# A change to a kernel

A Trainium2 kernel in raw Bass. Each change is traced through the code before it is run; then its result is given, and at the end why.

## The inputs

From the reference program:

~~~python
D_MODEL = 1024
BATCH = 1
SEQ = 1024
DEPTH = 1
HEAD_DIM = 64
A_HEADS = 8
B_HEADS = 8
IDX_HEADS = 8
IDX_DIM = 64
DILATED_PATTERNS = ((128, 1), (512, 4), (2048, 16))
TOPK_MAX = 256
D_A = A_HEADS * HEAD_DIM
D_B = B_HEADS * HEAD_DIM
D_FF = ((8 * D_MODEL + 767) // 768) * 256
ROPE_THETA = 10000.0
RMS_EPS = 1e-6
BLOCK = 128
ATTN_SCALE = HEAD_DIM ** -0.5
IDX_SCALE = (IDX_DIM ** -0.5) * (IDX_HEADS ** -0.5)
IN_SPLITS = (D_A, D_A, D_A, D_B, HEAD_DIM, HEAD_DIM, IDX_HEADS * IDX_DIM, IDX_DIM, IDX_HEADS, D_MODEL, D_MODEL)
IN_OFFSETS = tuple(int(o) for o in np.cumsum(IN_SPLITS)[:-1])
D_IN = int(sum(IN_SPLITS))
MLA_HEADS = 4
MLA_NOPE = 128
MLA_ROPE = 64
MLA_V = 128
Q_LORA = D_MODEL // 4
KV_LORA = D_MODEL // 8
MLA_QK = MLA_NOPE + MLA_ROPE
MLA_WIDTH = MLA_HEADS * MLA_V
DIFF_HEADS = 4
DIFF_D = 64
DIFF_V = 2 * DIFF_D
DIFF_QK_WIDTH = DIFF_HEADS * 2 * DIFF_D
DIFF_WIDTH = DIFF_HEADS * DIFF_V
MIX_WIDTH = MLA_WIDTH + DIFF_WIDTH
D_FF_2 = 4 * D_MODEL
def setup_inputs(seed=0):
    out = dict(first_inputs(seed))
    for name, value in second_inputs(seed + 1).items():
        if name != "x":
            out[name + "_2"] = value
    return out
def setup_inputs(seed=0):
    import zlib
    import numpy as np
    out = dict(_drawn_inputs(seed))
    spreads = {}
    factors = {'norm_mix': 4.861,
     'norm_ffn': 2.951,
     'attn_norm_w_2': 2.816,
     'q_a_norm_w_2': 8.0,
     'kv_a_norm_w_2': 8.0,
     'mla_q_norm_w_2': 8.0,
     'mla_k_norm_w_2': 8.0,
     'diff_q_norm_w_2': 5.674,
     'diff_k_norm_w_2': 6.226,
     'diff_out_norm_w_2': 41.178,
     'mlp_norm_w_2': 9.195}
    for name, (base, spread) in spreads.items():
        noise = np.random.default_rng([zlib.crc32(name.encode()), seed]).standard_normal(out[name].shape)
        drawn = base * np.exp(spread * noise) if base else spread * noise
        out[name] = __import__('jax').numpy.asarray(drawn.astype(out[name].dtype))
    for name, factor in factors.items():
        out[name] = (out[name] * factor).astype(out[name].dtype)
    return out
~~~

## The kernel

This version passes the check below. Parts that the changes do not touch are left out, as marked.

~~~python
from contextlib import ExitStack
import math
import numpy as np
import concourse.bass as bass
from concourse import mybir
F32 = mybir.dt.float32
F32R = mybir.dt.float32r
ACT = mybir.ActivationFunctionType
ALU = mybir.AluOpType
AX = mybir.AxisListType
P = 128
T = 1024
D = 1024
QT = T // P
DC = D // P
HALF = 512
CH = P * DC
HD = 64
TOPK = 256
D_FF = 2816
D_FF2 = 4096
EPS = 1e-6
ATTN_SCALE = HD ** -0.5
IDX_SCALE = (HD ** -0.5) * (8 ** -0.5)
MLA_QK = 192
MLA_SCALE = MLA_QK ** -0.5
LAM_INIT = 0.8 - 0.6 * math.exp(0.0)
MASKED = -1e30
UNREACHABLE = -3e38
TAKEN = -3.4e38
SPAN = 1920
QA, KA, VA, QB, KB, VB, QI, KI, WI, GA, GB = 0, 512, 1024, 1536, 2048, 2112, 2176, 2688, 2752, 2760, 3784
CQ, CKV, KR, DQ, DK, DV = 0, 256, 384, 448, 960, 1472
GAINS = {"mix": (0, 8), "ffn": (8, 8), "final": (16, 8), "attn2": (24, 8), "mlp2": (32, 8), "q_a": (40, 2),
# ... lines 35 to 57 left out
    def __init__(self, sem, known):
        self.sem, self.known, self.count = sem, known, 0
    def mark(self, *key, by=1):
        self.count += by
        self.known[key] = self.count
        return self.sem, by
    def at(self, *key):
        return self.sem, self.known.get(key, 1) if self.known is not None else 1
    def loop(self, *key, total):
        self.known[key] = self.count
        self.count += total
        return self.count - total
    def base(self, *key):
        return self.known.get(key, 0)
def emit(nc, known, a):
    ctx = ExitStack()
    with ctx:
        _emit(nc, ctx, known, a)
def _emit(nc, ctx, known, a):
    base0 = (nc.sbuf_base + 63) // 64 * 64
    def at(name, offset, shape, dt=F32):
        return nc.alloc_sbuf_tensor_at(name, shape, dt, offset=base0 + offset)
    K = 1024
    G1, G2, WB, M0, X0, R0 = 0, 64 * K, 128 * K, 152 * K, 152 * K + 7424, 184 * K + 7424
    g1h, g1l = at("g1_hi", G1, [P, DC, T], F32R), at("g1_lo", G1 + 32 * K, [P, DC, T], F32R)
# ... lines 83 to 88 left out
    ones = at("ones_sb", M0 + 4608, [P, P])
    blocks = at("blocks_sb", M0 + 5120, [P, P])
    causal = at("causal_sb", M0 + 5632, [P, P])
    gains = at("gains", M0 + 6144, [P, 58])
    eps_c = at("eps_c", M0 + 6400, [P, 1])
    lam_v = at("lam_v", M0 + 6464, [HD, 8])
    lam_e = at("lam_e", M0 + 6528, [P, 4])
    mn = at("mn", M0 + 6592, [P, 8])
# ... lines 97 to 100 left out
    tab = at("tab", M0 + 7104, [HD, 4])
# ... lines 102 to 117 left out
    acc_at = [sum(P * (j + 1) for j in range(i)) for i in range(QT + 1)]
    acc = at("idx_acc", G2 + 46 * K, [P, acc_at[QT]])
    xt = [at(f"xt{s}", G2 + 16 * K + 4 * K * s, [P, QT, P]) for s in range(DC)]
    xs = [at(f"xs{s}", G2 + 8 * K + 4 * K * s, [P, T]) for s in range(2)]
    gst_a = at("gst_a", X0 + 16 * K, [P, T])
    zb = at("rope_in", X0 + 20 * K, [P, T])
    gst_b = [at(f"gst_b{s}", R0 + 4 * K * s, [P, T]) for s in range(2)]
    abias = at("abias_sb", X0 + 24 * K, [P, T])
    vf = at("v_f", X0 + 28 * K, [P, T])
    oh = at("onehot_sb", G1, [HD, 2 * T])
    ohr = at("onehot_r", G1 + 8 * K, [HD, 2 * T], F32R)
    brow = [at(f"brow{s}", G1 + 16 * K + 8 * K * s, [P, 2 * T]) for s in range(2)]
    tabf, tabh = at("tab_full", G1 + 32 * K, [HD, P]), at("tab_hi", G1 + 33 * K, [HD, P], F32R)
    tabr = at("tab_parts", G1 + 34 * K, [HD, P], F32R)
    sgab = [at("sg_a", R0 + 8 * K, [P, T]), at("sg_b", R0 + 12 * K, [P, T])]
    ta, tb = at("t_a", R0, [P, T]), at("t_b", R0 + 4 * K, [P, T])
    NB = {"x": X0, "r": R0, "y": X0 + 16 * K}
# ... lines 135 to 150 left out
    sqr = [at(f"sqr{s}", G1 + 4 * K + 4 * K * s, [P, T]) for s in range(3)]
# ... lines 152 to 160 left out
    sqn = [at(f"sqn{s}", G1 + 16 * K + 4 * K * s, [P, T]) for s in range(2)]
# ... lines 162 to 166 left out
    big = [ctx.enter_context(nc.psum_tensor(f"big{s}", [P, T], F32)) for s in range(2)]
    tbank = [ctx.enter_context(nc.psum_tensor(f"tbank{s}", [P, HALF], F32)) for s in range(2)]
    obank = [ctx.enter_context(nc.psum_tensor(f"obank{s}", [P, HALF], F32)) for s in range(2)]
    def dram(name, shape):
        return nc.dram_tensor(name, shape, F32, kind="Internal").ap()
    x_spill = dram("x_spill", [DC, P, T])
    g_spill = dram("g_spill", [2 * DC, P, T])
    b_spill = dram("b_spill", [4, P * 2 * T])
    def sig(name):
        return Signal(ctx.enter_context(nc.semaphore(name)), known.setdefault(name, {}))
    w_in_dma = [sig(f"w_loaded{s}") for s in range(2)]
    s_whi, s_wlo = sig("w_hi_done"), sig("w_lo_done")
    s_big = sig("big_done")
    s_rel = sig("big_released")
    s_arel = sig("big_read_act")
    s_tb, s_te = sig("tbank_done"), sig("tbank_read")
    s_o, s_oe = sig("obank_done"), sig("obank_read")
    s_cst = [sig(f"const{n}") for n in range(4)]
    s_xl = [sig(f"x_loaded{s}") for s in range(DC)]
    s_sp = [sig(f"spilled{s}") for s in range(2)]
    s_bsp = [sig(f"bias_spilled{s}") for s in range(2)]
    s_bl = [sig(f"bias_loaded{s}") for s in range(2)]
    s_gsp = [sig(f"gate_spilled{s}") for s in range(2)]
# ... lines 190 to 193 left out
    s_nh, s_sq = sig("norm_hi"), sig("norm_square")
    s_nl = sig("norm_lo")
    s_ss = sig("squares_summed")
# ... lines 197 to 207 left out
    s_mm, s_msq = sig("max_prepared"), sig("head_squares")
# ... lines 209 to 212 left out
    def cols(w, c0, n=P, k0=0, kn=None):
        kn = w.shape[0] if kn is None else kn
        return w[k0:k0 + kn, c0:c0 + n].rearrange("(k p) m -> p k m", p=P)
    def raw(s, k, m, o=0):
        return w_raw[s][:, o:o + k * m].rearrange("p (k m) -> p k m", k=k)
    pieces = {}
    def std(name, w, c0, k0=0, kn=None):
        kn_ = w.shape[0] if kn is None else kn
        pieces[name] = lambda s: [(raw(s, kn_ // P, P), cols(w, c0, P, k0, kn_))]
    def mixed(name, w, parts):
        pieces[name] = lambda s: [(raw(s, DC, P)[:, :, m0:m0 + n], cols(w, c0, n)) for m0, c0, n in parts]
# ... lines 224 to 273 left out
    S = []
    add = lambda *x: S.append(x)
    for h in range(4):
        add("biasrow", h)
    add("lam")
    for j in range(DC):
        add("xin", j)
    add("rope", "qi0")
    add("ss", "mix")
    add("tables", "b1")
    add("rope", "qi1")
    add("kiwi")
    add("wi_t")
    add("idx", 0)
    add("rope", "qi2")
    add("idx", 1)
    add("rope", "qi3")
    add("idx", 2)
    add("lin", "va0")
    add("rope", "qa0")
    add("rope", "ka0")
    add("idx", 3)
# ... lines 296 to 299 left out
    def topk(us):
        n0 = len(rounds) - len(left)
        t = 0.0
        while left and t + cost(left[0][0]) / 2 < us:
            t += cost(left.pop(0)[0])
        n1 = len(rounds) - len(left)
        if n1 > n0:
            add("topk", n0, n1)
    def topk_until(tile):
        n0 = len(rounds) - len(left)
        while left and left[0][0] < tile:
            left.pop(0)
        n1 = len(rounds) - len(left)
        if n1 > n0:
            add("topk", n0, n1)
# ... lines 315 to 327 left out
            for f in filler.get(n, []):
                add(*f)
        return prev
    A_TOPK, B_TOPK, FILL_TOPK = 0.7, 1.5, 9.0
    add("v_t", "va0")
    carry = None
    gate = iter(range(16))
# ... lines 335 to 352 left out
    def mask_for(s):
        i = s[2]
        if i not in masked:
            masked.add(i)
            if i >= 2:
                topk_until(i + 1)
                add("mask", i)
# ... lines 360 to 402 left out
    mnorms = [(q, h) for h in range(4) for q in "qk"]
# ... lines 404 to 428 left out
    def chunk_of(stage, x):
        if stage in ("rope", "lin"):
            return x[0]
        if stage in ("kiwi", "kbvb", "uqr"):
            return stage
        if stage == "krope":
            return "kr"
        if stage == "gate":
            return f"ga{x[0]}" if x[0] < DC else f"gb{x[0] - DC}"
        if stage in ("up", "mh", "out"):
            return f"{stage}{x[0]}"
        return f"out2_{x[0]}" if stage == "out2" else None
# ... lines 441 to 444 left out
        elif stage in ("mlp1", "mlp2"):
# ... lines 446 to 449 left out
    W = {name: w for w, name in enumerate(order)}
    NW = len(order)
# ... lines 452 to 473 left out
    def keys(st, i):
        return P * (i + 1) if st["causal"] else T
    def tgroups(st):
        last = st["tiles"][1] if st["causal"] else QT - 1
        return [[k for k in (k0, k0 + 1) if k <= last] for k0 in range(0, last + 1, 2)]
# ... lines 479 to 500 left out
    def gst(j):
        return gst_b[j % 2] if j in gates_in_b else gst_a
    def nb_of(key):
        if key in ("q_a", "kv_a"):
            return nb["y"]
        if key == "attn2":
            return nb["f"]
        return nb["x" if key == "mix" else "r"]
    def ss_of(key):
        return sskv if key == "kv_a" else nb_of(key)["ss"]
    def root_of(key):
        return nb_of(key)["rt"]
    def r_of(key):
        return {"kv_a": rkv, "final": r_fin}.get(key, r_rep)
    def load_bias(sp, h):
        sp.wait_ge(*s_bsp[h % 2].at(h))
        rows = b_spill[h][127:127 + P * (2 * T - 1)].rearrange("(p m) -> p m", p=P)
        sp.dma_start(dbias[h % 2][:, :], rows[:, 0:SPAN]).then_inc(*s_bl[h % 2].mark(h, by=16))
    pair = {}
    block = ctx.enter_context(nc.Block())
    @block.tensor
    def _(pe):
        jobs = []
        tn, on, pn = [0], [0], [0]
        def take(key, by):
            n = len(jobs)
            if n >= 2:
                last, reader = jobs[n - 2]
                pe.wait_ge(*reader.at(*last))
            jobs.append((key, by))
            pair[key] = n % 2
            return big[n % 2]
        def passes(out, m, slot, terms):
            total = len(terms)
            for n, (col, hi, lo, ready) in enumerate(terms):
                if ready is not None:
                    pe.wait_ge(*ready)
                for q, (w, x) in enumerate(((w_hi, hi), (w_hi, lo), (w_lo, hi))):
                    for h in range(2):
                        ins = pe.matmul(out[0:m, HALF * h:HALF * h + HALF], w[slot][:, col:col + m],
                                        x[:, HALF * h:HALF * h + HALF], start=(n == 0 and q == 0),
                                        stop=(n == total - 1 and q == 2))
            return ins
        def weight_job(name, key, m, terms, by=s_rel, end=True):
            w = W[name]
            pe.wait_ge(s_wlo.sem, w + 1)
            out = take(key, by)
            passes(out, m, w % 2, terms).then_inc(*s_big.mark(*key))
            if end:
                s_big.known[("w", w)] = s_big.count
        def chunk_terms(xh, xl, n=DC, k0=0, ready=None, col=0):
            return [(col + P * k, xh[:, k0 + k, :], xl[:, k0 + k, :], ready(k) if ready else None) for k in range(n)]
        def full_product(key, by, terms):
            out = take(key, by)
            for h in range(2):
                for n, (w, x) in enumerate(terms):
                    ins = pe.matmul(out[:, HALF * h:HALF * h + HALF], w, x[:, HALF * h:HALF * h + HALF],
                                    start=n == 0, stop=n == len(terms) - 1)
            ins.then_inc(*s_big.mark(*key))
        def to_tokens(name, src, r0, m, ready, per_bank):
            pe.wait_ge(*ready)
            for b in range(QT // per_bank):
                if tn[0] >= 2:
                    pe.wait_ge(s_te.sem, tn[0] - 1)
                for q in range(per_bank):
                    i = per_bank * b + q
                    ins = pe.transpose(tbank[tn[0] % 2][:, m * q:m * q + m], src[r0:r0 + m, P * i:P * i + P],
                                       ident[r0:r0 + m, r0:r0 + m])
                ins.then_inc(*s_tb.mark("t", name, b))
                tn[0] += 1
        pe.wait_ge(*s_cst[0].at())
        pe.wait_ge(*s_mm.at("ones"))
        seen = set()
        def once(tag, *waits):
            if tag not in seen:
                seen.add(tag)
                for w in waits:
                    pe.wait_ge(*w)
        for stage, *x in S:
            if stage == "biasrow":
                h, = x
                pe.wait_ge(*s_mm.at("tabr", h))
                for q in range(2):
                    out = take(("br", h, q), s_rel)
                    for b in range(2):
                        ins = pe.matmul(out[:, HALF * b:HALF * b + HALF], tabr[:, :],
                                        ohr[:, T * q + HALF * b:T * q + HALF * b + HALF], start=True, stop=True)
                    ins.then_inc(*s_big.mark("br", h, q))
            elif stage == "lam":
                pe.wait_ge(*s_mm.at("lamp"))
                out = take(("lam",), s_arel)
                pe.matmul(out[:, 0:2], ones[0:HD, :], lam_v[:, 4:6], start=True, stop=True).then_inc(*s_big.mark("lam"))
            elif stage == "xin":
                j, = x
                pe.wait_ge(*s_xl[j].at("xin", j))
                out = take(("xin", j), s_rel)
                for i in range(QT):
                    ins = pe.transpose(out[:, P * i:P * i + P], xt[j][:, i, :], ident[:, :])
                ins.then_inc(*s_big.mark("xin", j))
            elif stage == "ss":
                key, = x
                n = {"q_a": 2, "kv_a": 1}.get(key, DC)
                pe.wait_ge(*s_ss.at(key, n - 1))
                full_product(("ss", key), s_rel if key == "attn2" else s_arel, [(ones[:, :], ss_of(key)[:, :])])
            elif stage in ("rope", "lin"):
# ... lines 606 to 766 left out
            elif stage == "dnorm":
                which, h = x
                pe.wait_ge(*s_msq.at(which, h))
                sq = nb["y"]["sq"][0 if which == "dq" else 1]
                full_product(("dnorm", which, h), s_arel, [(blocks[:, :], sq[:, :])])
            elif stage == "donorm":
                h, = x
                pe.wait_ge(*s_msq.at("do", h))
                full_product(("donorm", h), s_arel, [(ones[:, :], nb["y"]["ss"][:, :])])
            elif stage == "uqr":
# ... lines 777 to 785 left out
                weight_job(f"mh{h}", ("mh", h, "v"), P, kv(1))
            elif stage == "mn1":
                which, h = x
                pe.wait_ge(*s_msq.at(which, h))
                r = HD * (h % 2)
                n = mnorms.index((which, h))
                rope_sq = sqr[h // 2 if which == "q" else 2]
                out = take(("mn", which, h), s_arel)
                for b in range(2):
                    c = slice(HALF * b, HALF * b + HALF)
                    pe.matmul(out[:, c], ones[:, :], sqn[n % 2][:, c], start=True, stop=False)
                    ins = pe.matmul(out[:, c], ones[r:r + HD, :], rope_sq[r:r + HD, c], start=False, stop=True)
                ins.then_inc(*s_big.mark("mn", which, h))
            elif stage == "yout":
                j, = x
                pe.wait_ge(*s_rel.at("mlp2", j))
# ... lines 802 to 806 left out
    def _(act):
        tn, pn, rn = [0], [0], [0]
        pt_log = []
        def split(w):
            if w >= NW:
                return
            act.wait_ge(*w_in_dma[w % 2].at(w))
            if w >= 2:
                act.wait_ge(*s_big.at("w", w - 2))
            act.activation(w_hi[w % 2][:, :], w_raw[w % 2][:, :], ACT.Copy).then_inc(*s_whi.mark(w))
        def norm(key, j, xj, ready, gain, dest, free=(), scale=1.0):
            act.wait_ge(*ready)
            for f in free:
                act.wait_ge(*f)
            g = GAINS[gain][0] + j
            n = nb_of(key)
            if dest is not None:
                act.activation(dest, xj, ACT.Copy, scale=gains[:, g:g + 1]).then_inc(*s_nh.mark(key, j))
            if j >= 2:
                act.wait_ge(*s_ss.at(key, j - 2))
            act.activation(n["sq"][j % 2][:, :], xj, ACT.Square, scale=scale).then_inc(*s_sq.mark(key, j))
        def read_bank(key, dest, width, free=()):
            act.wait_ge(*s_tb.at(*key))
            for f in free:
                act.wait_ge(*f)
            src = tbank[tn[0] % 2][:, 0:width]
            if len(dest.shape) == 3:
                src = src.rearrange("p (i m) -> p i m", i=dest.shape[1])
            act.activation(dest, src, ACT.Copy).then_inc(*s_te.mark(*key))
            tn[0] += 1
        def root(key, mean, dest, free=(), final=None):
            final = dest if final is None else final
            if rt_log:
                act.wait_ge(*s_r.at(*rt_log[-1]))
            rt_log.append(key)
            act.wait_ge(*s_big.at(*key))
            for f in free:
                act.wait_ge(*f)
            act.activation(dest, big[pair[key]][:, :], ACT.Ln, scale=mean, bias=eps_c[:, :]).then_inc(*s_arel.mark(*key))
            act.wait_ge(*s_arel.at(*key))
            act.activation(final, dest, ACT.Exp, scale=-0.5).then_inc(*s_r.mark(*key))
        def exp_ln_tables():
            act.preload_act_table_set("natural_log_exp_and_others")
        swap_log, rt_log = [], []
        def take_out(key, rows):
            act.wait_ge(*s_big.at(*key))
            if swap_log:
                act.wait_ge(*s_swap.at(*swap_log[-1]))
                act.wait_ge(*(s_hn if swap_log[-1] in (("kiwi",), ("kbvb",)) else s_cos).at(*swap_log[-1]))
            act.activation(zb[0:rows, :], big[pair[key]][0:rows, :], ACT.Copy).then_inc(*s_arel.mark(*key))
            swap_log.append(key)
        exps = []
        def exp_next():
            if exps:
                key, p, c = exps.pop(0)
                act.wait_ge(*s_rel.at(*key))
                act.activation(p, p, ACT.Exp, scale=-1.0, bias=mn[:, c:c + 1], accum_out=sm[:, c:c + 1]).then_inc(*s_ex.mark(*key))
        act.wait_ge(*s_cst[1].at())
        act.wait_ge(*s_mm.at("ones"))
        split(0)
        for stage, *x in S:
# ... lines 868 to 874 left out
                take_out((x[0],), P)
            elif stage in ("kiwi", "kbvb"):
                take_out((stage,), HD + 8 if stage == "kiwi" else P)
            if stage == "lam":
                act.wait_ge(*s_big.at("lam"))
                act.activation(lam_e[:, 0:2], big[pair[("lam",)]][:, 0:2], ACT.Exp).then_inc(*s_arel.mark("lam"))
            elif stage == "xin":
                j, = x
                norm("mix", j, xs[j % 2][:, :], s_rel.at("xin", j), "mix", g1h[:, j, :],
                     [s_bsp[0].at(2), s_bsp[1].at(3)] if j == 0 else [])
            elif stage == "ss" and x[0] == "attn2":
                t, u = nb["r"]["sq"]
                act.wait_ge(*s_rel.at("ss", "attn2"))
                act.activation(u[:, :], t[:, :], ACT.Ln, scale=1 / D, bias=eps_c[:, :]).then_inc(*s_arel.mark("ln", "attn2"))
                act.wait_ge(*s_arel.at("ln", "attn2"))
                act.activation(u[:, :], u[:, :], ACT.Exp, scale=-0.5).then_inc(*s_r.mark("ss", "attn2"))
            elif stage == "ss":
                key, = x
# ... lines 893 to 1054 left out
    def _(dve):
        def step(ins, *key):
            ins.then_inc(*s_dv.mark(*key))
            dve.wait_ge(s_dv.sem, s_dv.count)
        rot_log = []
        on = [0]
        def rope(key, z, rows, ready):
            if rot_log:
                dve.wait_ge(*s_rot.at(*rot_log[-1]))
            dve.wait_ge(*ready)
            rot_log.append(key)
            dve.tensor_tensor(rot1[0:rows, :], z[0:rows, :], cosr[0:rows, :], ALU.mult).then_inc(*s_cos.mark(*key))
        def norm_lo(key, j, xj, gain, hi, lo):
            g = GAINS[gain][0] + j
            dve.wait_ge(*s_nh.at(key, j))
            dve.scalar_tensor_tensor(out=lo, in0=xj, scalar=gains[:, g:g + 1], in1=hi.bitcast(F32), op0=ALU.mult,
                                     op1=ALU.subtract).then_inc(*s_nl.mark(key, j))
        def scaled(key, dest, ps, r, *free):
            dve.wait_ge(*s_big.at(*key))
            for f in free:
                dve.wait_ge(*f)
            dve.tensor_tensor(dest, ps, r, ALU.mult).then_inc(*s_rel.mark(*key))
        dve.memset(ones[:, :], 1.0)
        dve.memset(eps_c[:, :], EPS).then_inc(*s_mm.mark("ones"))
        dve.wait_ge(*s_cst[0].at())
        dve.wait_ge(*s_cst[1].at())
        dve.wait_ge(*s_mm.at("ones"))
        g = GAINS["dout"][0]
        step(dve.tensor_scalar(gains[:, g:g + 1], gains[:, g:g + 1], 1.0 - LAM_INIT, None, ALU.mult), "gain")
        g, ga, gb = (GAINS[n][0] for n in ("both", "final", "attn2"))
        step(dve.tensor_tensor(gains[:, g:g + DC], gains[:, ga:ga + DC], gains[:, gb:gb + DC], ALU.mult), "gains")
        acc_seen = set()
        for stage, *x in S:
            if stage == "biasrow":
                h, = x
                if h:
                    dve.wait_ge(*s_big.at("br", h - 1, 1))
                else:
                    dve.tensor_copy(ohr[:, :], oh[:, :])
                step(dve.tensor_scalar(tabf[:, :], ones[0:HD, :], tab[:, h:h + 1], 1.0 / ATTN_SCALE, ALU.mult, ALU.mult), "tf", h)
                step(dve.tensor_copy(tabh[:, :], tabf[:, :]), "th", h)
                dve.tensor_copy(tabr[0:32, :], tabf[0:32, :])
                dve.tensor_tensor(tabr[32:HD, :], tabf[32:HD, :], tabh[32:HD, :].bitcast(F32),
                                  ALU.subtract).then_inc(*s_mm.mark("tabr", h))
                for q in range(2):
                    dve.wait_ge(*s_big.at("br", h, q))
                    if h >= 2 and q == 0:
                        dve.wait_ge(*s_bsp[h % 2].at(h - 2))
                    dve.tensor_copy(brow[h % 2][:, T * q:T * q + T], big[pair[("br", h, q)]][:, :]).then_inc(*s_rel.mark("br", h, q))
            elif stage == "lam":
                dve.tensor_tensor(lam_v[:, 4:6], lam_v[:, 0:4:2], lam_v[:, 1:4:2], ALU.mult).then_inc(*s_mm.mark("lamp"))
                dve.wait_ge(*s_arel.at("lam"))
                dve.scalar_tensor_tensor(out=lam_e[:, 2:3], in0=lam_e[:, 1:2], scalar=LAM_INIT, in1=lam_e[:, 0:1],
                                         op0=ALU.subtract, op1=ALU.subtract).then_inc(*s_fin.mark("lam"))
            elif stage == "xin":
                j, = x
                dve.wait_ge(*s_big.at("xin", j))
                if j >= 2:
                    dve.wait_ge(*s_sp[j % 2].at("xin", j - 2))
                    dve.wait_ge(*s_sq.at("mix", j - 2))
                    dve.wait_ge(*s_nl.at("mix", j - 2))
                dve.tensor_copy(xs[j % 2][:, :], big[pair[("xin", j)]][:, :]).then_inc(*s_rel.mark("xin", j))
                norm_lo("mix", j, xs[j % 2][:, :], "mix", g1h[:, j, :], g1l[:, j, :])
            elif stage == "ss":
                key, = x
                t, u = nb["r"]["sq"]
# ... lines 1121 to 1123 left out
                elif key == "attn2":
                    dve.wait_ge(*s_big.at("ss", key))
                    dve.tensor_tensor(t[:, :], big[pair[("ss", key)]][:, :], t[:, :], ALU.mult).then_inc(*s_rel.mark("ss", key))
                    dve.wait_ge(*s_r.at("ss", key))
                    step(dve.tensor_tensor(r_rep[:, :], r_fin[:, :], u[:, :], ALU.mult), "r of both")
# ... lines 1129 to 1374 left out
            elif stage == "x1":
                j, = x
                gcol = GAINS["final"][0] + j
                xj = xres[:, j, :]
                dve.wait_ge(*s_sq.at("attn2", j))
                dve.scalar_tensor_tensor(out=xj, in0=xj, scalar=gains[:, gcol:gcol + 1], in1=r_fin[:, :], op0=ALU.mult,
                                         op1=ALU.mult).then_inc(*s_hn.mark("x1", j))
# ... lines 1382 to 1391 left out
                gcol = GAINS[gain][0]
                dve.scalar_tensor_tensor(out=z, in0=z, scalar=gains[:, gcol:gcol + 1], in1=rt[:, :], op0=ALU.mult,
                                         op1=ALU.mult).then_inc(*s_hn.mark(*out))
            elif stage == "mn2":
                which, h = x
                r = HD * (h % 2)
                dve.wait_ge(*s_r.at("mn", which, h))
                z = (mqn if which == "q" else mkn)[h][:, :]
                g = GAINS[f"m{which}_n"][0]
# ... lines 1401 to 1406 left out
            elif stage == "yout":
                j, = x
                dve.wait_ge(*s_big.at("yout", j))
                if j >= 2:
                    dve.wait_ge(*s_out[j % 2].at(j - 2))
                dve.tensor_copy(yst[j % 2][:, :, :].rearrange("p i m -> p (i m)"), big[pair[("yout", j)]][:, :]).then_inc(*s_rel.mark("yout", j))
    @block.gpsimd
    def _(pool):
        def split(w):
            if w >= NW:
                return
            s = w % 2
            pool.wait_ge(s_whi.sem, w + 1)
            pool.tensor_tensor(w_lo[s][:, :], w_raw[s][:, :], w_hi[s][:, :].bitcast(F32), ALU.subtract).then_inc(*s_wlo.mark(w))
        def add_squares(key, j):
            n = nb_of(key)
            pool.wait_ge(*s_sq.at(key, j))
            sq = n["sq"][j % 2][:, :]
            if j == 0:
                ins = pool.tensor_copy(ss_of(key)[:, :], sq)
            else:
                pool.wait_ge(*s_ss.at(key, j - 1))
                ins = pool.tensor_tensor(ss_of(key)[:, :], ss_of(key)[:, :], sq, ALU.add)
            ins.then_inc(*s_ss.mark(key, j))
        def rope_add(key, dest, rows, free):
            pool.wait_ge(*s_swap.at(*key))
            pool.wait_ge(*s_cos.at(*key))
            pool.tensor_tensor(rot2[0:rows, :], rot2[0:rows, :], sinr[0:rows, :], ALU.mult).then_inc(*s_sin.mark(*key))
            pool.wait_ge(*s_sin.at(*key))
            for f in free:
                pool.wait_ge(*f)
            pool.tensor_tensor(dest[0:rows, :], rot1[0:rows, :], rot2[0:rows, :], ALU.add).then_inc(*s_rot.mark(*key))
        split(0)
        for stage, *x in S:
# ... lines 1441 to 1454 left out
            elif stage == "uqr":
                for pr in range(2):
                    rope_add(("uqr", pr), mqr[pr], P, [])
            elif stage == "up":
                j, = x
                pool.wait_ge(*s_mgh.at("m", j))
                pool.tensor_tensor(g1l[:, j, :], ta[:, :], g1h[:, j, :].bitcast(F32), ALU.subtract).then_inc(*s_mgl.mark("m", j))
            elif stage in ("out", "out2"):
                add_squares("ffn" if stage == "out" else "mlp2", x[0])
# ... lines 1464 to 1466 left out
            elif stage in ("mlp1", "mlp2"):
                one = stage == "mlp1"
                for gi, (f0, fn) in enumerate(groups1 if one else groups2):
# ... lines 1470 to 1501 left out
                    else:
                        s_wlo.count += DC
                        with pool.Fori(0, DC // 2, 1) as i:
                            for u in range(2):
                                sl = (w0 + u + 1) % 2
                                pool.wait_ge(s_whi.sem, i * 2 + (w1 + u + 2))
                                pool.tensor_tensor(w_lo[sl][:, :], w_raw[sl][:, :], w_hi[sl][:, :].bitcast(F32),
                                                   ALU.subtract).then_inc(s_wlo.sem, 1)
    @block.sync
    def _(sp):
        def load(w):
            if w >= NW:
                return
            if w >= 2:
                sp.wait_ge(s_wlo.sem, w - 1)
            w_in_dma[w % 2].known[("before", w)] = w_in_dma[w % 2].count
            for dst, src in pieces[order[w]](w % 2):
                sp.dma_start(dst, src).then_inc(*w_in_dma[w % 2].mark(w, by=16))
        def column(name, col, rows, src, n=1):
            sp.dma_start(gains[rows[0]:rows[1], col:col + n], src, allow_slow_non_contiguous=True).then_inc(*s_cst[1].mark(by=16))
        swap_log = []
        def swap(key, z, rows, ready):
            sp.wait_ge(*ready)
            if swap_log:
                sp.wait_ge(*s_rot.at(*swap_log[-1]))
            for b in range(0, rows, 32):
                e = b + 32 if b % HD == 0 else b - 32
                sp.dma_start(rot2[b:b + 32, :], z[e:e + 32, :]).then_inc(*s_swap.mark(*key, by=16))
            swap_log.append(key)
        def x_tile(j):
            sp.dma_start(xt[j][:, :, :], a["x"][0].rearrange("(i p) d -> p i d", p=P)[:, :, P * j:P * j + P]).then_inc(
                *s_xl[j].mark("xin", j, by=16))
        sp.dma_start(ident[:, :], a["ident"]).then_inc(*s_cst[0].mark(by=16))
        for r in (0, 32):
            sp.dma_start(oh[r:r + 32, :], a["onehot"]).then_inc(*s_cst[0].mark(by=16))
            sp.dma_start(tab[r:r + 32, :], a["rel_bias_2"]).then_inc(*s_cst[0].mark(by=16))
        for j in range(DC):
            x_tile(j)
        for n, v in enumerate(("lambda_q1_2", "lambda_k1_2", "lambda_q2_2", "lambda_k2_2")):
            sp.dma_start(lam_v[:, n:n + 1], a[v].rearrange("a d -> d a"), allow_slow_non_contiguous=True).then_inc(*s_cst[1].mark(by=16))
        for name, v in (("mix", "norm_mix"), ("ffn", "norm_ffn"), ("final", "norm_final"), ("attn2", "attn_norm_w_2"),
                        ("mlp2", "mlp_norm_w_2"), ("q_a", "q_a_norm_w_2"), ("kv_a", "kv_a_norm_w_2"), ("dout", "diff_out_norm_w_2")):
            vec = a[v] if len(a[v].shape) == 1 else a[v][0]
            column(name, GAINS[name][0], (0, P), vec.rearrange("(j p) -> p j", p=P), GAINS[name][1])
# ... lines 1546 to 1550 left out
            v = f"diff_{q}_norm_w_2"
            for r in (0, HD):
                column("", GAINS[f"d{q}"][0], (r, r + HD), a[v][0].rearrange("(p j) -> p j", j=1))
        load(0)
        load(1)
        for t, n in ((cosr, "cos_t"), (sinr, "sin_t")):
            sp.dma_start(t[:, :], a[n]).then_inc(*s_tabl.mark("b1", by=16))
        for t, n in ((abias, "abias"), (causal, "causal"), (blocks, "blocks")):
            sp.dma_start(t[:, :], a[n]).then_inc(*s_cst[2].mark(by=16))
        for stage, *x in S:
            if chunk_of(stage, x):
# ... lines 1562 to 1570 left out
                    swap(("uqr", pr), krz, P, s_rel.at("uqr", pr))
            if stage == "biasrow":
                h, = x
                for q in range(2):
                    sp.wait_ge(*s_rel.at("br", h, q))
                sp.dma_start(b_spill[h].rearrange("(p m) -> p m", p=P), brow[h % 2][:, :]).then_inc(*s_bsp[h % 2].mark(h, by=16))
            elif stage == "xin":
                j, = x
                sp.wait_ge(*s_rel.at("xin", j))
                sp.dma_start(x_spill[j], xs[j % 2][:, :]).then_inc(*s_sp[j % 2].mark("xin", j, by=16))
            elif stage in ("kiwi", "kbvb"):
                buf = kib if stage == "kiwi" else kbb
                sp.wait_ge(*s_rot.at(stage))
# ... lines 1584 to 1587 left out
                sp.dma_start(g_spill[j], gst(j)[:, :]).then_inc(*s_gsp[j % 2].mark(j, by=16))
            elif stage == "ysplit":
                sp.wait_ge(*s_yl.at(DC - 1))
                for n in range(2):
                    sp.wait_ge(*s_gsp[n].at(2 * DC - 2 + n))
                    sp.wait_ge(*s_sp[n].at("xin", DC - 2 + n))
                for n in range(2):
                    sp.dma_start(sgab[n][:, :], g_spill[DC * n]).then_inc(*s_gl[n].mark(0, by=16))
                sp.dma_start(xres[:, :, :], x_spill.rearrange("j p t -> p j t")).then_inc(*s_xres.mark("out", by=16))
            elif stage == "up":
                j, = x
# ... lines 1599 to 1664 left out
_INS = ["x", "norm_mix", "w_in", "w_up_a", "w_up_b", "w_out", "norm_ffn", "w_gate", "w_up", "w_down", "norm_final",
# ... lines 1666 to 1668 left out
def kernel(**inputs):
# ... lines 1670 to 1674 left out
    for _ in range(2):
        nc = _bacc.Bacc("TRN2", target_bir_lowering=False, num_devices=1)
        a = {n: nc.dram_tensor(f"in_{n}", v.shape, F32, kind="ExternalInput").ap() for n, v in arrays.items()}
        a["out"] = nc.dram_tensor("out_0", (1, T, D), F32, kind="ExternalOutput").ap()
# ... lines 1679 to 1682 left out
~~~

## The check

Each version is built for the chip and then run in the instruction-level simulator with its race detector on. The run must end, and the outputs must be finite and agree with the reference within bounds. A version can fail by a data race, a semaphore race, a deadlock, NaN or inf, wrong values, a read of memory that it has not written, or a refusal by the build. The simulator fills memory that was never written with NaN and refuses most reads of bytes that still belong to an earlier tile.

## Change 1, to the kernel above

~~~diff
--- before.py
+++ after.py
@@ -118,7 +118,7 @@
     acc_at = [sum(P * (j + 1) for j in range(i)) for i in range(QT + 1)]
     acc = at("idx_acc", G2 + 46 * K, [P, acc_at[QT]])
     xt = [at(f"xt{s}", G2 + 16 * K + 4 * K * s, [P, QT, P]) for s in range(DC)]
-    xs = [at(f"xs{s}", G2 + 8 * K + 4 * K * s, [P, T]) for s in range(2)]
+    xs = [at(f"xs{s}", G2 + 4 * K * s, [P, T]) for s in range(3)]
     gst_a = at("gst_a", X0 + 16 * K, [P, T])
     zb = at("rope_in", X0 + 20 * K, [P, T])
     gst_b = [at(f"gst_b{s}", R0 + 4 * K * s, [P, T]) for s in range(2)]
@@ -127,8 +127,8 @@
     oh = at("onehot_sb", G1, [HD, 2 * T])
     ohr = at("onehot_r", G1 + 8 * K, [HD, 2 * T], F32R)
     brow = [at(f"brow{s}", G1 + 16 * K + 8 * K * s, [P, 2 * T]) for s in range(2)]
-    tabf, tabh = at("tab_full", G1 + 32 * K, [HD, P]), at("tab_hi", G1 + 33 * K, [HD, P], F32R)
-    tabr = at("tab_parts", G1 + 34 * K, [HD, P], F32R)
+    tabf, tabh = at("tab_full", G1 + 32 * K, [HD, 4 * P]), at("tab_hi", G1 + 34 * K, [HD, 4 * P], F32R)
+    tabr = at("tab_parts", G1 + 36 * K, [HD, 4 * P], F32R)
     sgab = [at("sg_a", R0 + 8 * K, [P, T]), at("sg_b", R0 + 12 * K, [P, T])]
     ta, tb = at("t_a", R0, [P, T]), at("t_b", R0 + 4 * K, [P, T])
     NB = {"x": X0, "r": R0, "y": X0 + 16 * K}
@@ -275,7 +275,6 @@
     add = lambda *x: S.append(x)
     for h in range(4):
         add("biasrow", h)
-    add("lam")
     for j in range(DC):
         add("xin", j)
     add("rope", "qi0")
@@ -283,13 +282,14 @@
     add("tables", "b1")
     add("rope", "qi1")
     add("kiwi")
+    add("lam")
+    add("rope", "qi2")
     add("wi_t")
     add("idx", 0)
-    add("rope", "qi2")
+    add("rope", "qi3")
     add("idx", 1)
-    add("rope", "qi3")
+    add("lin", "va0")
     add("idx", 2)
-    add("lin", "va0")
     add("rope", "qa0")
     add("rope", "ka0")
     add("idx", 3)
@@ -328,7 +328,7 @@
             for f in filler.get(n, []):
                 add(*f)
         return prev
-    A_TOPK, B_TOPK, FILL_TOPK = 0.7, 1.5, 9.0
+    A_TOPK, B_TOPK, FILL_TOPK = 0.4, 2.0, 8.5
     add("v_t", "va0")
     carry = None
     gate = iter(range(16))
@@ -579,11 +579,11 @@
         for stage, *x in S:
             if stage == "biasrow":
                 h, = x
-                pe.wait_ge(*s_mm.at("tabr", h))
+                pe.wait_ge(*s_mm.at("tabr"))
                 for q in range(2):
-                    out = take(("br", h, q), s_rel)
+                    out = take(("br", h, q), s_arel if q else s_rel)
                     for b in range(2):
-                        ins = pe.matmul(out[:, HALF * b:HALF * b + HALF], tabr[:, :],
+                        ins = pe.matmul(out[:, HALF * b:HALF * b + HALF], tabr[:, P * h:P * h + P],
                                         ohr[:, T * q + HALF * b:T * q + HALF * b + HALF], start=True, stop=True)
                     ins.then_inc(*s_big.mark("br", h, q))
             elif stage == "lam":
@@ -786,16 +786,8 @@
                 weight_job(f"mh{h}", ("mh", h, "v"), P, kv(1))
             elif stage == "mn1":
                 which, h = x
-                pe.wait_ge(*s_msq.at(which, h))
-                r = HD * (h % 2)
-                n = mnorms.index((which, h))
-                rope_sq = sqr[h // 2 if which == "q" else 2]
-                out = take(("mn", which, h), s_arel)
-                for b in range(2):
-                    c = slice(HALF * b, HALF * b + HALF)
-                    pe.matmul(out[:, c], ones[:, :], sqn[n % 2][:, c], start=True, stop=False)
-                    ins = pe.matmul(out[:, c], ones[r:r + HD, :], rope_sq[r:r + HD, c], start=False, stop=True)
-                ins.then_inc(*s_big.mark("mn", which, h))
+                pe.wait_ge(*s_ss.at("mn", which, h))
+                full_product(("mn", which, h), s_arel, [(ones[:, :], sqn[mnorms.index((which, h)) % 2][:, :])])
             elif stage == "yout":
                 j, = x
                 pe.wait_ge(*s_rel.at("mlp2", j))
@@ -861,7 +853,6 @@
                 key, p, c = exps.pop(0)
                 act.wait_ge(*s_rel.at(*key))
                 act.activation(p, p, ACT.Exp, scale=-1.0, bias=mn[:, c:c + 1], accum_out=sm[:, c:c + 1]).then_inc(*s_ex.mark(*key))
-        act.wait_ge(*s_cst[1].at())
         act.wait_ge(*s_mm.at("ones"))
         split(0)
         for stage, *x in S:
@@ -875,12 +866,20 @@
                 take_out((x[0],), P)
             elif stage in ("kiwi", "kbvb"):
                 take_out((stage,), HD + 8 if stage == "kiwi" else P)
-            if stage == "lam":
+            if stage == "biasrow":
+                h, = x
+                act.wait_ge(*s_big.at("br", h, 1))
+                if h >= 2:
+                    act.wait_ge(*s_bsp[h % 2].at(h - 2))
+                act.activation(brow[h % 2][:, T:2 * T], big[pair[("br", h, 1)]][:, :], ACT.Copy).then_inc(*s_arel.mark("br", h, 1))
+            elif stage == "lam":
                 act.wait_ge(*s_big.at("lam"))
                 act.activation(lam_e[:, 0:2], big[pair[("lam",)]][:, 0:2], ACT.Exp).then_inc(*s_arel.mark("lam"))
             elif stage == "xin":
                 j, = x
-                norm("mix", j, xs[j % 2][:, :], s_rel.at("xin", j), "mix", g1h[:, j, :],
+                if j == 0:
+                    act.wait_ge(*s_cst[1].at())
+                norm("mix", j, xs[j % 3][:, :], s_rel.at("xin", j), "mix", g1h[:, j, :],
                      [s_bsp[0].at(2), s_bsp[1].at(3)] if j == 0 else [])
             elif stage == "ss" and x[0] == "attn2":
                 t, u = nb["r"]["sq"]
@@ -1077,44 +1076,46 @@
         dve.memset(ones[:, :], 1.0)
         dve.memset(eps_c[:, :], EPS).then_inc(*s_mm.mark("ones"))
         dve.wait_ge(*s_cst[0].at())
-        dve.wait_ge(*s_cst[1].at())
         dve.wait_ge(*s_mm.at("ones"))
-        g = GAINS["dout"][0]
-        step(dve.tensor_scalar(gains[:, g:g + 1], gains[:, g:g + 1], 1.0 - LAM_INIT, None, ALU.mult), "gain")
-        g, ga, gb = (GAINS[n][0] for n in ("both", "final", "attn2"))
-        step(dve.tensor_tensor(gains[:, g:g + DC], gains[:, ga:ga + DC], gains[:, gb:gb + DC], ALU.mult), "gains")
         acc_seen = set()
         for stage, *x in S:
             if stage == "biasrow":
                 h, = x
-                if h:
-                    dve.wait_ge(*s_big.at("br", h - 1, 1))
-                else:
+                if h == 0:
                     dve.tensor_copy(ohr[:, :], oh[:, :])
-                step(dve.tensor_scalar(tabf[:, :], ones[0:HD, :], tab[:, h:h + 1], 1.0 / ATTN_SCALE, ALU.mult, ALU.mult), "tf", h)
-                step(dve.tensor_copy(tabh[:, :], tabf[:, :]), "th", h)
-                dve.tensor_copy(tabr[0:32, :], tabf[0:32, :])
-                dve.tensor_tensor(tabr[32:HD, :], tabf[32:HD, :], tabh[32:HD, :].bitcast(F32),
-                                  ALU.subtract).then_inc(*s_mm.mark("tabr", h))
-                for q in range(2):
-                    dve.wait_ge(*s_big.at("br", h, q))
-                    if h >= 2 and q == 0:
-                        dve.wait_ge(*s_bsp[h % 2].at(h - 2))
-                    dve.tensor_copy(brow[h % 2][:, T * q:T * q + T], big[pair[("br", h, q)]][:, :]).then_inc(*s_rel.mark("br", h, q))
+                    for n in range(4):
+                        ins = dve.tensor_scalar(tabf[:, P * n:P * n + P], ones[0:HD, :], tab[:, n:n + 1], 1.0 / ATTN_SCALE, ALU.mult, ALU.mult)
+                    step(ins, "tf")
+                    step(dve.tensor_copy(tabh[:, :], tabf[:, :]), "th")
+                    dve.tensor_copy(tabr[0:32, :], tabf[0:32, :])
+                    dve.tensor_tensor(tabr[32:HD, :], tabf[32:HD, :], tabh[32:HD, :].bitcast(F32),
+                                      ALU.subtract).then_inc(*s_mm.mark("tabr"))
+                dve.wait_ge(*s_big.at("br", h, 0))
+                if h >= 2:
+                    dve.wait_ge(*s_bsp[h % 2].at(h - 2))
+                dve.tensor_copy(brow[h % 2][:, 0:T], big[pair[("br", h, 0)]][:, :]).then_inc(*s_rel.mark("br", h, 0))
             elif stage == "lam":
+                dve.wait_ge(*s_cst[3].at())
+                g = GAINS["dout"][0]
+                step(dve.tensor_scalar(gains[:, g:g + 1], gains[:, g:g + 1], 1.0 - LAM_INIT, None, ALU.mult), "gain")
+                g, ga, gb = (GAINS[n][0] for n in ("both", "final", "attn2"))
+                step(dve.tensor_tensor(gains[:, g:g + DC], gains[:, ga:ga + DC], gains[:, gb:gb + DC], ALU.mult), "gains")
                 dve.tensor_tensor(lam_v[:, 4:6], lam_v[:, 0:4:2], lam_v[:, 1:4:2], ALU.mult).then_inc(*s_mm.mark("lamp"))
                 dve.wait_ge(*s_arel.at("lam"))
                 dve.scalar_tensor_tensor(out=lam_e[:, 2:3], in0=lam_e[:, 1:2], scalar=LAM_INIT, in1=lam_e[:, 0:1],
                                          op0=ALU.subtract, op1=ALU.subtract).then_inc(*s_fin.mark("lam"))
             elif stage == "xin":
                 j, = x
+                if j == 0:
+                    dve.wait_ge(*s_cst[1].at())
                 dve.wait_ge(*s_big.at("xin", j))
-                if j >= 2:
-                    dve.wait_ge(*s_sp[j % 2].at("xin", j - 2))
-                    dve.wait_ge(*s_sq.at("mix", j - 2))
-                    dve.wait_ge(*s_nl.at("mix", j - 2))
-                dve.tensor_copy(xs[j % 2][:, :], big[pair[("xin", j)]][:, :]).then_inc(*s_rel.mark("xin", j))
-                norm_lo("mix", j, xs[j % 2][:, :], "mix", g1h[:, j, :], g1l[:, j, :])
+                if j >= 3:
+                    dve.wait_ge(*s_sp[(j - 3) % 2].at("xin", j - 3))
+                    dve.wait_ge(*s_sq.at("mix", j - 3))
+                    dve.wait_ge(*s_nl.at("mix", j - 3))
+                dve.tensor_copy(xs[j % 3][:, :], big[pair[("xin", j)]][:, :]).then_inc(*s_rel.mark("xin", j))
+                for i in ([j - 1] if j else []) + ([j] if j == DC - 1 else []):
+                    norm_lo("mix", i, xs[i % 3][:, :], "mix", g1h[:, i, :], g1l[:, i, :])
             elif stage == "ss":
                 key, = x
                 t, u = nb["r"]["sq"]
@@ -1455,6 +1456,12 @@
             elif stage == "uqr":
                 for pr in range(2):
                     rope_add(("uqr", pr), mqr[pr], P, [])
+            elif stage == "mn1":
+                which, h = x
+                r = slice(HD * (h % 2), HD * (h % 2) + HD)
+                z, rope_sq = sqn[mnorms.index((which, h)) % 2], sqr[h // 2 if which == "q" else 2]
+                pool.wait_ge(*s_msq.at(which, h))
+                pool.tensor_tensor(z[r, :], z[r, :], rope_sq[r, :], ALU.add).then_inc(*s_ss.mark("mn", which, h))
             elif stage == "up":
                 j, = x
                 pool.wait_ge(*s_mgh.at("m", j))
@@ -1517,8 +1524,8 @@
             w_in_dma[w % 2].known[("before", w)] = w_in_dma[w % 2].count
             for dst, src in pieces[order[w]](w % 2):
                 sp.dma_start(dst, src).then_inc(*w_in_dma[w % 2].mark(w, by=16))
-        def column(name, col, rows, src, n=1):
-            sp.dma_start(gains[rows[0]:rows[1], col:col + n], src, allow_slow_non_contiguous=True).then_inc(*s_cst[1].mark(by=16))
+        def column(name, col, rows, src, n=1, done=s_cst[3]):
+            sp.dma_start(gains[rows[0]:rows[1], col:col + n], src, allow_slow_non_contiguous=True).then_inc(*done.mark(by=16))
         swap_log = []
         def swap(key, z, rows, ready):
             sp.wait_ge(*ready)
@@ -1535,11 +1542,14 @@
         for r in (0, 32):
             sp.dma_start(oh[r:r + 32, :], a["onehot"]).then_inc(*s_cst[0].mark(by=16))
             sp.dma_start(tab[r:r + 32, :], a["rel_bias_2"]).then_inc(*s_cst[0].mark(by=16))
+        column("mix", GAINS["mix"][0], (0, P), a["norm_mix"][0].rearrange("(j p) -> p j", p=P), DC, s_cst[1])
         for j in range(DC):
             x_tile(j)
+        load(0)
+        load(1)
         for n, v in enumerate(("lambda_q1_2", "lambda_k1_2", "lambda_q2_2", "lambda_k2_2")):
-            sp.dma_start(lam_v[:, n:n + 1], a[v].rearrange("a d -> d a"), allow_slow_non_contiguous=True).then_inc(*s_cst[1].mark(by=16))
-        for name, v in (("mix", "norm_mix"), ("ffn", "norm_ffn"), ("final", "norm_final"), ("attn2", "attn_norm_w_2"),
+            sp.dma_start(lam_v[:, n:n + 1], a[v].rearrange("a d -> d a"), allow_slow_non_contiguous=True).then_inc(*s_cst[3].mark(by=16))
+        for name, v in (("ffn", "norm_ffn"), ("final", "norm_final"), ("attn2", "attn_norm_w_2"),
                         ("mlp2", "mlp_norm_w_2"), ("q_a", "q_a_norm_w_2"), ("kv_a", "kv_a_norm_w_2"), ("dout", "diff_out_norm_w_2")):
             vec = a[v] if len(a[v].shape) == 1 else a[v][0]
             column(name, GAINS[name][0], (0, P), vec.rearrange("(j p) -> p j", p=P), GAINS[name][1])
@@ -1551,8 +1561,6 @@
             v = f"diff_{q}_norm_w_2"
             for r in (0, HD):
                 column("", GAINS[f"d{q}"][0], (r, r + HD), a[v][0].rearrange("(p j) -> p j", j=1))
-        load(0)
-        load(1)
         for t, n in ((cosr, "cos_t"), (sinr, "sin_t")):
             sp.dma_start(t[:, :], a[n]).then_inc(*s_tabl.mark("b1", by=16))
         for t, n in ((abias, "abias"), (causal, "causal"), (blocks, "blocks")):
@@ -1571,13 +1579,13 @@
                     swap(("uqr", pr), krz, P, s_rel.at("uqr", pr))
             if stage == "biasrow":
                 h, = x
-                for q in range(2):
-                    sp.wait_ge(*s_rel.at("br", h, q))
+                sp.wait_ge(*s_rel.at("br", h, 0))
+                sp.wait_ge(*s_arel.at("br", h, 1))
                 sp.dma_start(b_spill[h].rearrange("(p m) -> p m", p=P), brow[h % 2][:, :]).then_inc(*s_bsp[h % 2].mark(h, by=16))
             elif stage == "xin":
                 j, = x
                 sp.wait_ge(*s_rel.at("xin", j))
-                sp.dma_start(x_spill[j], xs[j % 2][:, :]).then_inc(*s_sp[j % 2].mark("xin", j, by=16))
+                sp.dma_start(x_spill[j], xs[j % 3][:, :]).then_inc(*s_sp[j % 2].mark("xin", j, by=16))
             elif stage in ("kiwi", "kbvb"):
                 buf = kib if stage == "kiwi" else kbb
                 sp.wait_ge(*s_rot.at(stage))
~~~

### Trace

**Step 1. The hunks.**
- `xs`: two slots at G2+8K..16K become three at G2+0..12K.
- `tabf`, `tabh`, `tabr`: widened to 4·P columns, G1+32K..38K.
- Stage list: "lam" moves behind "kiwi"; qi2 and qi3 move before "wi_t"/idx 0 and idx 1; "va0" moves before idx 2; TOPK constants change.
- PE biasrow: one `tabr` wait, column slices, and the reader of q=1 becomes `s_arel`.
- PE mn1: one product instead of two, waiting on `s_ss`.
- ACT: the early `s_cst[1]` wait moves to xin 0; ACT copies the second half of each bias row; xs is indexed j % 3.
- DVE: gain steps move into "lam" behind `s_cst[3]`; tables are built once; xin waits use j-3; `norm_lo` is deferred by one.
- Pool: new mn1 addition.
- SP: gains split over `s_cst[1]` and `s_cst[3]`; `load(0)` and `load(1)` come earlier; bias spill waits for both readers; x spill uses xs[j % 3] but keeps `s_sp[j % 2]`.

**Step 2. Table space.** `tabf` is 512·4 = 2048 bytes per partition: 32K..34K, then `tabh` 34K..36K and `tabr` 36K..38K. `g1l` starts at G1+32K, so g1l[0] covers 32K..36K and g1l[1] covers 36K..40K. Can `norm_lo` 0 or 1 overwrite a table still in use? DVE has waited for `s_big.at("xin", 0)`, and PE matmuls complete in program order, so all biasrow reads are over. `dve.wait_ge(*s_big.at("xin", j))` closes it.

**Step 3. Biasrow.** Are all four heads built before PE reads? Four `tensor_scalar` writes fill columns 0..511, `step(ins, "tf")` waits on the last, and the cast and subtraction precede `s_mm.mark("tabr")`. DVE is a strict FIFO, so the last write's signal covers the earlier ones. PE reads `tabr[:, P * h:P * h + P]`, with h=3 at 384..511, in range.

PSUM jobs alternate: (0,0) in big0, (0,1) in big1, (1,0) in big0. Job (1,0) waits `s_rel.at("br", 0, 0)` and job (1,1) waits `s_arel.at("br", 0, 1)`. DVE reads big0 and ACT reads big1, so the halves use different banks. For h=2, both writers wait `s_bsp[0].at(0)` = 16 before rewriting brow[0]. Spill 2 is issued only after both writers, so spill 0 had completed. That semaphore never has two transfers in flight.

**Step 4. brow under g1h.** brow occupies G1+16K..32K, which is g1h[4..7]. ACT at j=0 waits for `s_bsp[0].at(2)` and `s_bsp[1].at(3)`, so later g1h writes are ordered after the spills. That wait is retained.

**Step 5. Gains.** Is "mix" loaded before its first read? `column("mix", ..., s_cst[1])` gives 16, and both ACT and DVE wait for it at xin 0. The other gains and `lam_v` are on `s_cst[3]`, awaited by DVE in "lam". ACT has no direct wait. However, its lam job waits `s_big.at("lam")`, PE waits `s_mm.at("lamp")`, and DVE marks that after the `s_cst[3]` wait. Later ACT gain reads follow that chain. Whether left-out lines also use `s_cst[3]` is not visible.

**Step 6. lam moved.** Does it cycle? DVE finishes its kiwi work, marks lamp, and waits for ACT; PE computes lam after kiwi; ACT takes kiwi out, then reads lam. PE's `take` waits for qi1's reader, already passed. No cycle appears in the printed lines.

**Step 7. qi2 before idx 0.** Its destination and free-slot waits are in the partly left-out rope_dest and product code, so this is not decided here.

**Step 8. xs slots, three deep.** Can DVE overwrite slot 0 at j=3 while it is used? It needs the ACT square (`s_sq` at 0), its own `norm_lo` 0, and the spill of xin 0.

`norm_lo` 0 is issued at j=1, `norm_lo` 1 at j=2, `norm_lo` 6 and 7 at j=7. So at j=3, `norm_lo` 0 is already queued and its wait can be met. The last trip handles both remaining entries.

The spill wait is `dve.wait_ge(*s_sp[(j - 3) % 2].at("xin", j - 3))`. Its semaphore is still selected by parity, while the slots have period 3. Question: what can be in flight on s_sp[0] when j=3 waits for 16?

**Step 9. Running s_sp by hand.** SP issues:
- xin 0: slot 0, s_sp[0], target 16.
- xin 1: slot 1, s_sp[1], target 16.
- xin 2: slot 2, s_sp[0], target 32.
- xin 3: slot 0, s_sp[1], target 32.

Before issuing xin 2, SP waits only for `s_rel.at("xin", 2)`. That signal comes from the DVE copy at j=2. With `if j >= 3`, that copy has no `s_sp` wait; it waits for `s_big.at("xin", 2)`. PE's xin 2 waits for its x load and, through `take`, for `s_rel.at("xin", 0)`. None of these waits for the completion of spill 0. The ACT waits concern `s_cst[1]`, `s_rel`, `s_bsp` and `s_ss`, none a spill of x.

Spills 0 and 2 can therefore both be in flight on s_sp[0]. DVE at j=3 waits for 16, meant to say that spill 0 landed. Can parts of both transfers supply it? The Trainium skill's DMA page says a transfer's increment is made of separate per-engine increments, that completion is not FIFO per issuing engine, and that two transfers in flight on one semaphore can satisfy the first one's wait early. Issue from the same SP queue closes nothing.

**Step 10. Compare with the previous form.** Before, j=2 waited for s_sp[0] at 16 before its copy, and spill 2 followed that copy, so only one transfer per semaphore was outstanding. After the change j=4 waits for s_sp[1] ≥ 16 (spill 1), while spill 3 also uses s_sp[1]. Copy 3 waits for s_sp[0] only, so the pattern repeats. j=5 waits for s_sp[0] ≥ 32 (spill 2) while spill 4 is already possible. The fault is systematic. Its consequence is that copy 3 may overwrite slot 0 during spill 0's read, a data race behind the ambiguous wait.

**Step 11. Remaining places.** mn1: Pool adds `rope_sq` onto 64 rows of `sqn`, and `ones` then sums all 128 rows, equal to the old two products. Both operands are SBUF at the same partitions, legal for Pool. It waits `s_msq`, and PE waits `s_ss.at("mn", which, h)`. `s_ss` is incremented by Pool in the printed code, in program order. The writer's reuse wait for `sqn` is left out. The new low xs addresses, G2+0..8K, are free of the printed buffers; the left-out allocations could share them.

**Step 12. Weighing.** The certain finding is the spill semaphore, reached early at xin 3: two unordered transfers increment s_sp[0] and a wait for 16 can be met by either's increments. The missing order holds on every schedule, even if timing happens to be benign. The overwrite of slot 0 is its possible consequence and ranks second. The unseen qi2 slot and G2 addresses remain smaller risks. The forecast is a semaphore race on the x spills.

Verdict before the run: it fails with a semaphore race (chance of passing: 8 in 100).

### Result

The version failed with a semaphore race.

~~~text
SemaphoreRace: SP (I-17413) increments semaphore 123:spilled0 from 16 to 32 and is not ordered after DVE (I-12861)'s wait for it >= 16, which can be met by SP (I-17409) (incremented it to 16) and also by this update: on hardware the wait may pass after either.
~~~

## Trying a fix

Step 9 found this: the updater is SP's spill of xin 2, which takes `spilled0` from 16 to 32; the waiter is DVE's copy 3, which needs 16 from the spill of xin 0. Mending the SP issue covers every same-parity pair and leaves the three `xs` slots alone.

~~~diff
--- before.py
+++ after.py
@@ -1586,4 +1586,6 @@
                 j, = x
                 sp.wait_ge(*s_rel.at("xin", j))
+                if j >= 2:
+                    sp.wait_ge(*s_sp[j % 2].at("xin", j - 2))
                 sp.dma_start(x_spill[j], xs[j % 3][:, :]).then_inc(*s_sp[j % 2].mark("xin", j, by=16))
             elif stage in ("kiwi", "kbvb"):
~~~

Spill j now follows the full count of spill j-2, so each `s_sp` semaphore has one transfer outstanding and DVE's 16 can come only from spill 0. The awaited transfer is already issued, so no cycle appears. Counts and the waits in "ysplit" stay valid, and waiting for spill 7 also covers spill 5. The remaining risk lies in left-out code: readers of the lower `xs` addresses, marks on `s_cst[3]`, and free waits for the moved qi2. Chance of passing: 76 in 100.

The patched version failed with a data race.

~~~text
RaceCondition: Serialization hazard (Pool instruction with Q7 core 4 reading SBUF partitions 64-79 then Pool instruction with Q7 core 0 reading SBUF partitions 64-79): the earlier instruction is Pool instruction #278 and engine Pool is only synchronized with Pool instructions through #277 when the current instruction issues; two Q7 cores both reading, or both writing, the same 16 SBUF partitions at the same time can corrupt data and hang the Pool engine (seen on trn2 hardware). Make the Pool engine wait for the earlier instruction's completion before it issues the current one.
Earlier instruction:
I-17059 :  PL TensorTensor wait:S[w_hi_done]>=142 out=[dt.float32r@w_lo1_58_set:[[1024, 128], [1, 1024]]] in=[dt.float32@w_raw1_54_set:[[1024, 128], [1, 1024]], dt.float32@w_hi1_56_set:[[1024, 128], [1, 1024]]] op=AluOpType.subtract  update:S[w_lo_done]++1
Current instruction:
[cut]
~~~

### A second try, on top of the first

The spill race is gone; a Pool fault that it hid now shows. The earlier instruction, #278, is a weight split into `w_lo1`, 128 partitions wide, so core 4 reads partitions 64-79. The current line is cut; likely it is change 1's "mn1" addition. For odd h, `r` starts at 64, and cores counted from there put core 0 on 64-79. `s_msq` orders neither the split before it nor, likewise, the full-width Pool work behind it. This repair puts a completion wait on both sides. Waiting on `s_wlo` would cover Pool work only up to the awaited split. A full-width Pool copy of one `z` column onto itself, awaited, covers every earlier Pool instruction, left-out ones included. Even heads start at 0 and use native cores; additions of both parities use cores 0-3, so they never put two cores on one partition.

~~~diff
--- before.py
+++ after.py
@@ -1462,5 +1462,10 @@
                 z, rope_sq = sqn[mnorms.index((which, h)) % 2], sqr[h // 2 if which == "q" else 2]
                 pool.wait_ge(*s_msq.at(which, h))
+                if h % 2:
+                    pool.tensor_copy(z[:, 0:1], z[:, 0:1]).then_inc(*s_ss.mark("mn in", which, h))
+                    pool.wait_ge(*s_ss.at("mn in", which, h))
                 pool.tensor_tensor(z[r, :], z[r, :], rope_sq[r, :], ALU.add).then_inc(*s_ss.mark("mn", which, h))
+                if h % 2:
+                    pool.wait_ge(*s_ss.at("mn", which, h))
             elif stage == "up":
                 j, = x
~~~

Each core performs its share of the copy after its earlier work, so the awaited completion puts every prior Pool instruction before the addition; the trailing wait holds later ones back. The copy keeps its bytes and follows `s_msq`. Four extra `s_ss` marks shift later targets, which the second build reads from `known`. That is sound if only Pool marks `s_ss`, as the printed code shows. Left-out reuse of `sqn` or `sqr`, or a third hidden fault, remains possible. Chance of passing: 80 in 100.

The patched version passed the check.

The last run bears out both patches together: neither message returns, and the cut line was likely the "mn1" addition, as the try said. It was not run on a chip. The patch cures both faults. It gives up the overlap of x spills two apart, and for odd heads that of the addition with Pool's work before it. No run tested the leading copy, its wait or the trailing wait alone.

## Why change 1 failed

The rule for the spills comes from the message and from the Trainium skill's DMA page: two transfers in flight on one semaphore can meet a wait meant for the first. The passing kernel had two `xs` slots, and copy 2 waited for spill 0 before its release let SP issue spill 2.

By that page a chip could be harmed: engine completions of spill 2 can fill the count, and copy 3 can overwrite `xs[0]` while spill 0 still reads it. That was not run.

The second fault has another rule, given by its message: where two Pool instructions both read, or both write, the same 16 SBUF partitions with different cores, Pool must wait for the earlier one's completion before it issues the later. A start at partition 64 moves the cores, and queue order does not hold them together. Before the change PE summed these rows, in `pe.matmul(out[:, c], ones[r:r + HD, :], rope_sq[r:r + HD, c], start=False, stop=True)`, so this Pool addition did not exist. This hazard is real on trn2.

The trace in hindsight. The forecast of the first failure was right, and step 9 decided it by running the spills by hand; step 10 correctly found what had protected the old form. The later waits of step 10, at j = 4 and j = 5, follow from the code but are not named in the message.

The second fault lay in the "mn1" hunk. Step 11 checked that both operands are in SBUF at the same partitions and called the addition legal for Pool, but did not ask which cores serve a start at partition 64, or what Pool runs before and after it. The first run hid this, because it stopped at the spill semaphore.

Steps 5, 7 and 11 left doubts that rest on left-out lines: other uses of `s_cst[3]`, the slots of qi2, the low G2 addresses and the reuse of `sqn`. The patched version leaves these arrangements as the change made them and passes, so under this check none of them caused a failure.

To carry over. When a ring of buffers written out by DMA gains a slot, check for each wait on a completion semaphore that every increment it does not count is ordered after that wait, or after the increments it counts. Several transfers may be in flight on one semaphore if each wait counts all of them. When work moves to Pool with operands that start past partition 0, count the cores from that start, and wait for completion between it and Pool work that puts other cores on those partitions, on both sides.
